# Earlier loading of the rotary inputs (positions, frequencies, sign) and a new order for the background work that runs beside the first attention head's projections

A Trainium2 kernel in Tile, reviewed for correctness before it was run.

## The reference

~~~python
import math
import jax
import jax.numpy as jnp
from jax import lax
import numpy as np
D_MODEL = 2048
BATCH = 1
SEQ = 256
DEPTH = 1
NORM_EPS = 1e-5
DILATED_CONFIGS = ((128, 1), (512, 4), (2048, 16))
N_ATTN_GROUPS = 3
ATTN_HEADS_PER_GROUP = 8
ATTN_HEAD_DIM = 128
ATTN_WIDTH = N_ATTN_GROUPS * ATTN_HEADS_PER_GROUP * ATTN_HEAD_DIM
ATTN_OUT_WIDTH = ATTN_HEADS_PER_GROUP * ATTN_HEAD_DIM
ATTN_BLOCK = 128
ROPE_DIMS = ATTN_HEAD_DIM // 4
ROPE_THETA = 500000.0
SSD_INNER = 2 * D_MODEL
SSD_HEAD_DIM = 64
SSD_HEADS = SSD_INNER // SSD_HEAD_DIM
SSD_GROUPS = 8
SSD_HEADS_PER_GROUP = SSD_HEADS // SSD_GROUPS
SSD_STATE = 128
SSD_CONV = 4
SSD_CHUNK = 128
SSD_CONV_CH = SSD_INNER + 2 * SSD_GROUPS * SSD_STATE
N_BRANCHES = 2
SPLIT_SIZES = (ATTN_WIDTH, ATTN_WIDTH, ATTN_WIDTH, ATTN_OUT_WIDTH, SSD_INNER, SSD_CONV_CH, SSD_HEADS, N_BRANCHES * D_MODEL)
D_IN_PROJ = sum(SPLIT_SIZES)
kernel_name = "hybrid_dilated_attn_ssd_gated_block"
def rms_norm(x, w):
    xf = x.astype(jnp.float32)
    xf = xf * lax.rsqrt(jnp.mean(xf * xf, axis=-1, keepdims=True) + NORM_EPS)
    return (xf * w.astype(jnp.float32)).astype(x.dtype)
def partial_rope(t, positions):
    half = ROPE_DIMS // 2
    inv_freq = ROPE_THETA ** (-jnp.arange(half, dtype=jnp.float32) / half)
    ang = positions.astype(jnp.float32)[..., None] * inv_freq
    cos = jnp.cos(ang)[:, :, None, None, :]
    sin = jnp.sin(ang)[:, :, None, None, :]
    tf = t.astype(jnp.float32)
    x1 = tf[..., :half]
    x2 = tf[..., half:ROPE_DIMS]
    out = jnp.concatenate([x1 * cos - x2 * sin, x2 * cos + x1 * sin, tf[..., ROPE_DIMS:]], axis=-1)
    return out.astype(t.dtype)
def dilated_group_attention(q, k, v, window, dilation):
    b, s, h, e = q.shape
    n_sub = window // dilation
    blk = ATTN_BLOCK
    span = dilation * blk
    sp = -(-s // span) * span
    nb = sp // span
    def to_blocks(t):
        t = jnp.pad(t, ((0, 0), (0, sp - s), (0, 0), (0, 0)))
        t = t.reshape(b, nb * blk, dilation, h, e).transpose(0, 2, 1, 3, 4)
        return t.reshape(b, dilation, nb, blk, h, e)
    def with_prev_block(t):
        prev = jnp.pad(t[:, :, :-1], ((0, 0), (0, 0), (1, 0), (0, 0), (0, 0), (0, 0)))
        return jnp.concatenate([prev, t], axis=3)
    qb = to_blocks(q)
    kc = with_prev_block(to_blocks(k))
    vc = with_prev_block(to_blocks(v))
    scale = ATTN_HEAD_DIM ** -0.5
    scores = jnp.einsum("brnqhe,brnkhe->brnhqk", qb, kc).astype(jnp.float32) * scale
    qi = jnp.arange(blk)[:, None]
    ki = jnp.arange(2 * blk)[None, :]
    dist = qi + blk - ki
    band = (dist >= 0) & (dist <= n_sub)
    has_prev = (jnp.arange(nb)[:, None, None] > 0) | (ki >= blk)[None]
    valid = band[None] & has_prev
    scores = jnp.where(valid[None, None, :, None], scores, -jnp.inf)
    m = jnp.max(scores, axis=-1, keepdims=True)
    p = jnp.exp(scores - m)
    den = jnp.sum(p, axis=-1)
    o = jnp.einsum("brnhqk,brnkhe->brnqhe", p, vc.astype(jnp.float32)) / jnp.swapaxes(den, -1, -2)[..., None]
    lse = jnp.swapaxes(m[..., 0] + jnp.log(den), -1, -2)
    def from_blocks(t):
        tail = t.shape[5:]
        t = t.reshape((b, dilation, nb * blk, h) + tail)
        t = jnp.moveaxis(t, 1, 2).reshape((b, sp, h) + tail)
        return t[:, :s]
    return from_blocks(o), from_blocks(lse)
def dilated_mixture_attention(q, k, v):
    b, s = q.shape[:2]
    outs, lses = [], []
    for g, (window, dilation) in enumerate(DILATED_CONFIGS):
        o, l = dilated_group_attention(q[:, :, g], k[:, :, g], v[:, :, g], window, dilation)
        outs.append(o)
        lses.append(l)
    w = jax.nn.softmax(jnp.stack(lses, axis=0), axis=0)
    out = jnp.sum(w[..., None] * jnp.stack(outs, axis=0), axis=0)
    return out.reshape(b, s, ATTN_OUT_WIDTH)
def causal_depthwise_conv(x, w, bias):
    y = lax.conv_general_dilated(
        x, w[:, None, :].astype(x.dtype), window_strides=(1,), padding=[(SSD_CONV - 1, 0)],
        dimension_numbers=("NWC", "WIO", "NWC"), feature_group_count=x.shape[-1])
    return y + bias.astype(x.dtype)
def segsum_exp(a):
    cs = jnp.cumsum(a, axis=-1)
    diff = cs[..., :, None] - cs[..., None, :]
    l = a.shape[-1]
    mask = jnp.tril(jnp.ones((l, l), dtype=bool))
    return jnp.exp(jnp.where(mask, diff, -jnp.inf))
def ssd_mixer(xbc, z, dt_raw, conv_w, conv_b, dt_bias, a_log, d_skip, norm_w):
    b, s, _ = xbc.shape
    G, J, P, N, L = SSD_GROUPS, SSD_HEADS_PER_GROUP, SSD_HEAD_DIM, SSD_STATE, SSD_CHUNK
    c = s // L
    xbc = jax.nn.silu(causal_depthwise_conv(xbc, conv_w, conv_b)).astype(jnp.float32)
    xs, bm, cm = jnp.split(xbc, [SSD_INNER, SSD_INNER + G * N], axis=-1)
    xs = xs.reshape(b, c, L, G, J, P)
    bm = bm.reshape(b, c, L, G, N)
    cm = cm.reshape(b, c, L, G, N)
    dt = jax.nn.softplus(dt_raw.astype(jnp.float32) + dt_bias.astype(jnp.float32)).reshape(b, c, L, G, J)
    a = -jnp.exp(a_log.astype(jnp.float32)).reshape(G, J)
    xdt = xs * dt[..., None]
    da = jnp.transpose(dt * a, (0, 1, 3, 4, 2))
    cs = jnp.cumsum(da, axis=-1)
    decay_in = segsum_exp(da)
    cb = jnp.einsum("bclgn,bcsgn->bcgls", cm, bm)
    y_diag = jnp.einsum("bcgls,bcgjls,bcsgjp->bclgjp", cb, decay_in, xdt)
    decay_to_end = jnp.exp(cs[..., -1:] - cs)
    chunk_states = jnp.einsum("bclgn,bcgjl,bclgjp->bcgjpn", bm, decay_to_end, xdt)
    chunk_decay = jnp.exp(cs[..., -1])
    def step(state, inp):
        decay, st = inp
        return state * decay[..., None, None] + st, state
    init = jnp.zeros((b, G, J, P, N), jnp.float32)
    _, prev = lax.scan(step, init, (jnp.moveaxis(chunk_decay, 1, 0), jnp.moveaxis(chunk_states, 1, 0)))
    prev = jnp.moveaxis(prev, 0, 1)
    y_off = jnp.einsum("bclgn,bcgjpn,bcgjl->bclgjp", cm, prev, jnp.exp(cs))
    y = y_diag + y_off + xs * d_skip.astype(jnp.float32).reshape(G, J, 1)
    y = y.reshape(b, s, SSD_INNER) * jax.nn.silu(z.astype(jnp.float32))
    return rms_norm(y, norm_w)
def setup_inputs(seed: int = 0) -> dict:
    key = jax.random.key(seed)
    ks = jax.random.split(key, 16)
    f32 = jnp.float32
    x = jax.random.normal(ks[0], (BATCH, SEQ, D_MODEL), f32)
    positions = (jnp.arange(SEQ, dtype=jnp.int32)[None, :]
                 + jax.random.randint(ks[1], (BATCH, 1), 0, 4096, dtype=jnp.int32))
    norm_w = 1.0 + 0.02 * jax.random.normal(ks[2], (DEPTH, D_MODEL), f32)
    w_in = jax.random.normal(ks[3], (DEPTH, D_MODEL, D_IN_PROJ), f32) * D_MODEL ** -0.5
    conv_w = jax.random.normal(ks[4], (DEPTH, SSD_CONV, SSD_CONV_CH), f32) * SSD_CONV ** -0.5
    conv_b = 0.02 * jax.random.normal(ks[5], (DEPTH, SSD_CONV_CH), f32)
    dt0 = jnp.exp(jax.random.uniform(ks[6], (DEPTH, SSD_HEADS), f32, math.log(1e-3), math.log(1e-1)))
    dt_bias = dt0 + jnp.log(-jnp.expm1(-dt0))
    a_log = jnp.log(jax.random.uniform(ks[7], (DEPTH, SSD_HEADS), f32, 1.0, 16.0))
    d_skip = 1.0 + 0.02 * jax.random.normal(ks[8], (DEPTH, SSD_HEADS), f32)
    ssd_norm_w = 1.0 + 0.02 * jax.random.normal(ks[9], (DEPTH, SSD_INNER), f32)
    w_attn_br = jax.random.normal(ks[10], (DEPTH, ATTN_OUT_WIDTH, D_MODEL), f32) * ATTN_OUT_WIDTH ** -0.5
    w_ssd_br = jax.random.normal(ks[11], (DEPTH, SSD_INNER, D_MODEL), f32) * SSD_INNER ** -0.5
    gate_b = 0.02 * jax.random.normal(ks[12], (DEPTH, N_BRANCHES, D_MODEL), f32)
    w_out = jax.random.normal(ks[13], (DEPTH, D_MODEL, D_MODEL), f32) * D_MODEL ** -0.5
    final_norm_w = 1.0 + 0.02 * jax.random.normal(ks[14], (D_MODEL,), f32)
    return {"x": x, "positions": positions, "norm_w": norm_w, "w_in": w_in, "conv_w": conv_w,
            "conv_b": conv_b, "dt_bias": dt_bias, "a_log": a_log, "d_skip": d_skip,
            "ssd_norm_w": ssd_norm_w, "w_attn_br": w_attn_br, "w_ssd_br": w_ssd_br,
            "gate_b": gate_b, "w_out": w_out, "final_norm_w": final_norm_w}
def reference(x, positions, norm_w, w_in, conv_w, conv_b, dt_bias, a_log, d_skip, ssd_norm_w,
              w_attn_br, w_ssd_br, gate_b, w_out, final_norm_w):
    b, s, _ = x.shape
    split_idx = [int(v) for v in np.cumsum(SPLIT_SIZES)[:-1]]
    h = x
    for layer in range(DEPTH):
        xn = rms_norm(h, norm_w[layer])
        proj = xn @ w_in[layer]
        q, k, v, z_attn, z_ssd, xbc, dt_raw, gate_logits = jnp.split(proj, split_idx, axis=-1)
        grp = (b, s, N_ATTN_GROUPS, ATTN_HEADS_PER_GROUP, ATTN_HEAD_DIM)
        q = partial_rope(q.reshape(grp), positions)
        k = partial_rope(k.reshape(grp), positions)
        v = v.reshape(grp)
        attn = dilated_mixture_attention(q, k, v)
        y_attn = (attn * jax.nn.silu(z_attn.astype(jnp.float32))).astype(x.dtype) @ w_attn_br[layer]
        ssd = ssd_mixer(xbc, z_ssd, dt_raw, conv_w[layer], conv_b[layer], dt_bias[layer],
                        a_log[layer], d_skip[layer], ssd_norm_w[layer])
        y_ssd = ssd.astype(x.dtype) @ w_ssd_br[layer]
        gates = jax.nn.sigmoid(gate_logits.reshape(b, s, N_BRANCHES, D_MODEL) + gate_b[layer])
        merged = gates[:, :, 0] * y_attn + gates[:, :, 1] * y_ssd
        h = h + merged @ w_out[layer]
    return rms_norm(h, final_norm_w)
_drawn_inputs = setup_inputs
def setup_inputs(seed=0):
    import zlib
    import numpy as np
    out = dict(_drawn_inputs(seed))
    spreads = {}
    factors = {'norm_w': 3.643,
     'conv_b': 15.256,
     'd_skip': 64.0,
     'ssd_norm_w': 28.891,
     'gate_b': 8.0,
     'final_norm_w': 7.75}
    for name, (base, spread) in spreads.items():
        noise = np.random.default_rng([zlib.crc32(name.encode()), seed]).standard_normal(out[name].shape)
        drawn = base * np.exp(spread * noise) if base else spread * noise
        out[name] = jnp.asarray(drawn.astype(out[name].dtype))
    for name, factor in factors.items():
        out[name] = (out[name] * factor).astype(out[name].dtype)
    return out
~~~

## The kernel before

This version passed the check below.

~~~python
import math
from contextlib import ExitStack
import numpy as np
import concourse.bacc as bacc
import concourse.bass as bass
import concourse.tile as tile
from concourse import mybir
from concourse.bass_utils import run_bass_kernel_spmd
from concourse.masks import make_identity
from concourse._compat import with_exitstack
F32 = mybir.dt.float32
FR = mybir.dt.float32r
BF = mybir.dt.bfloat16
I32 = mybir.dt.int32
AF = mybir.ActivationFunctionType
OP = mybir.AluOpType
PSUM = bass.MemoryType.PSUM
P = 128
S = 256
DM = 2048
KT = DM // P
HEADS = 8
NG = 3
HD = 128
GROUPS = 8
GH = 8
SSD_HEADS = GROUPS * GH
ROT = 32
CONV = 4
EPS = 1e-5
SCALE = HD ** -0.5
NEG = -1e30
C1 = 6.28125
C2 = 1.93500518798828125e-3
C3 = 3.0133989639580249786376953125e-07
C4 = 2.0 * math.pi - C1 - C2 - C3
ROUND = 12582912.0
PI_LOW = 3.1415925
HALF = 2048.0
WARM = 16
@with_exitstack
def block_kernel(ctx: ExitStack, tc: tile.TileContext, a: dict, out: bass.AP):
    nc = tc.nc
    act, dve, pe, sp, pool = nc.scalar, nc.vector, nc.tensor, nc.sync, nc.gpsimd
    consts = ctx.enter_context(tc.tile_pool(name="consts", bufs=1))
    big = ctx.enter_context(tc.tile_pool(name="big", bufs=1))
    wts = ctx.enter_context(tc.tile_pool(name="wts", bufs=2))
    work = ctx.enter_context(tc.tile_pool(name="work", bufs=1))
    psum = ctx.enter_context(tc.tile_pool(name="psum", bufs=1, space=PSUM))
    cs_dram = nc.dram_tensor("cs_rows", (SSD_HEADS, S), F32, kind="Internal").ap()
    def ps(name, cols, bufs):
        return psum.tile([P, cols], F32, name=name, bufs=bufs)
    def ps_main():
        return ps("mm", 512, 4)
    def ps_tp():
        return ps("tp", 512, 1)
    def ps_o():
        return ps("po", 512, 1)
    def ps_sc():
        return ps("sc", 512, 2)
    def w_tile(name, cols, bufs):
        return work.tile([P, cols], F32, name=name, bufs=bufs)
    def g1():
        return w_tile("g1", 256, 4)
    def s1():
        return w_tile("s1", 256, 3)
    def small(name, eng=pool):
        t = consts.tile(list(a[name].shape), F32, name=name + "_sb")
        eng.dma_start(t, a[name])
        return t
    def every_row(dst, name, eng=pool):
        src = a[name]
        eng.dma_start(dst, bass.AP(tensor=src.tensor, offset=src.offset, ap=[[0, dst.shape[0]], [1, src.shape[1]]]))
    pending = []
    def step(n=2):
        for _ in range(n):
            if pending:
                try:
                    next(pending[0])
                except StopIteration:
                    pending.pop(0)
    def flush():
        while pending:
            step()
    def weights(src, parts=1):
        cols = src.free_size()
        with tc.high_priority(offset=100000):
            raw = wts.tile([P, 1024], F32, name="raw", bufs=5)
            hi = wts.tile([P, 1024], FR, name="hi", bufs=4)
            lo = wts.tile([P, 1024], FR, name="lo", bufs=4)
            for i in range(parts):
                c = slice(i * cols // parts, (i + 1) * cols // parts)
                sp.dma_start(raw[:, c], src[:, c])
                act.copy(hi[:, c], raw[:, c])
                dve.tensor_sub(lo[:, c], raw[:, c], hi[:, c].bitcast(F32))
        return hi, lo
    def project(src, rhs, n=KT):
        step()
        pt = ps_main()
        for k in range(0, n, 2):
            if k % 8 == 0:
                hi, lo = weights(src[:, k:k + 8].rearrange("p k c -> p (k c)"))
            w = [slice((k + i) % 8 * P, ((k + i) % 8 + 1) * P) for i in range(2)]
            for i in range(2):
                pe.matmul(pt, hi[:, w[i]], rhs[:, k + i].rearrange("p a t -> p (a t)"), start=k + i == 0, stop=False)
            for i in range(2):
                pe.matmul(pt[:, :S], lo[:, w[i]], rhs[:, k + i, 0], start=False, stop=k + i == n - 1)
        return pt
    NBK = 512
    def tokens(src, lhs, n=KT):
        po = [ps_main(), ps_main()]
        for kc in range(n // 2):
            if kc % 2 == 0:
                step()
            hi, lo = weights(src[kc])
            for k in range(2):
                kk = kc * 2 + k
                w = slice(k * NBK, (k + 1) * NBK)
                for t in range(2):
                    tk = slice(t * P, (t + 1) * P)
                    pe.matmul(po[t], lhs[:, kk, 0, tk], hi[:, w], start=kk == 0, stop=False)
                    pe.matmul(po[t], lhs[:, kk, 0, tk], lo[:, w], start=False, stop=False)
                    pe.matmul(po[t], lhs[:, kk, 1, tk], hi[:, w], start=False, stop=kk == n - 1)
        return po
    def evac(dst, pt, scale=1.0):
        tmp = g1()
        if scale != 1.0:
            act.mul(tmp, pt[:, S:], scale)
            dve.scalar_tensor_tensor(dst, pt[:, :S], scale, tmp, op0=OP.mult, op1=OP.add)
        else:
            act.copy(tmp, pt[:, S:])
            dve.tensor_add(dst, pt[:, :S], tmp)
    def silu_half(dst, half):
        th = g1()
        act.activation(th, half, AF.Tanh)
        dve.scalar_tensor_tensor(dst, th, 1.0, half, op0=OP.add, op1=OP.mult)
    def split(dst, src):
        act.copy(dst[:, 0], src)
        dve.tensor_sub(dst[:, 1], src, dst[:, 0].bitcast(F32))
    with tc.high_priority(offset=100000):
        nw = small("norm_w", sp)
    ones = consts.tile([P, P], F32, name="ones")
    dve.memset(ones, 1.0)
    with tc.high_priority(offset=100000):
        first = consts.tile([P, 1], F32, name="first")
        act.activation(first, ones[:, :1], AF.Copy)
    ident = consts.tile([P, P], F32, name="ident")
    make_identity(nc, ident)
    warm = ps_main()
    for _ in range(WARM):
        pe.matmul(warm[:, :P], ones, ones, start=True, stop=True)
    xs = big.tile([P, KT, 2, S], FR, name="xs")
    xw = big.tile([P, KT, S], F32, name="xw", tag="ysum")
    xr = big.tile([P, 2, DM], F32, name="xr", tag="oT")
    xu = big.tile([P, KT, 2, S], FR, name="xu", tag="ym")
    def load_x(i):
        k = slice(2 * i, 2 * i + 2)
        with tc.high_priority(offset=100000):
            for part in ((slice(0, 1), slice(1, 2)) if i == 0 else (k,)):
                sp.dma_start(xw[:, part], a["xT"][:, part])
        with tc.high_priority(offset=100000):
            for part in ((slice(0, 1), slice(1, 2)) if i == 0 else (k,)):
                for kk in range(part.start, part.stop):
                    dve.tensor_scalar(xw[:, kk], xw[:, kk], nw[:, kk:kk + 1], None, op0=OP.mult)
                act.copy(xu[:, part, 0], xw[:, part])
                dve.tensor_sub(xu[:, part, 1], xw[:, part], xu[:, part, 0].bitcast(F32))
    def rsqrt_mean(dst, total, n, tmp, tmp2):
        dve.tensor_scalar(tmp, total, 1.0 / n, EPS, op0=OP.mult, op1=OP.add)
        act.activation(tmp2, tmp, AF.Sqrt)
        dve.reciprocal(dst, tmp2)
        dve.tensor_mul(tmp2, tmp, dst)
        dve.scalar_tensor_tensor(tmp2, tmp2, -0.5, dst, op0=OP.mult, op1=OP.mult)
        dve.scalar_tensor_tensor(dst, tmp2, 1.5, dst, op0=OP.add, op1=OP.mult)
    H = SSD_HEADS
    NV = NG * HD
    def apart(v):
        return v.rearrange("p (a h) -> p h a", h=2)
    def value_product(src, rhs, n, before=None):
        pv = [ps_main(), ps_main()]
        for kc in range(8):
            if before is not None:
                before(kc)
            hi, lo = weights(src[kc], 2 if before is not None and kc == 0 else 1)
            for k in range(2):
                kk = kc * 2 + k
                w = slice(k * n, (k + 1) * n)
                x_hi, x_lo = apart(rhs[:, kk, 0]), apart(rhs[:, kk, 1])
                for t in range(2):
                    pe.matmul(pv[t][:, :n], x_hi[:, t], hi[:, w], start=kk == 0, stop=False)
                    pe.matmul(pv[t][:, :n], x_hi[:, t], lo[:, w], start=False, stop=False)
                    pe.matmul(pv[t][:, :n], x_lo[:, t], hi[:, w], start=False, stop=kk == KT - 1)
        return pv
    def values(pv):
        v = w_tile("v", 2 * NV, 1).rearrange("p (t c) -> p t c", t=2)
        for t in range(2):
            act.copy(v[:, t], pv[t][:, :NV])
        return v
    tok = consts.tile([P, 5, H], F32, name="tok")
    dt_b = consts.tile([P, H], F32, name="dt_b")
    a_neg = consts.tile([SSD_HEADS, 1], F32, name="a_neg")
    pv0 = value_product(a["w_v0"], xu, NV + H, before=load_x)
    rcol = work.tile([P, 12], F32, name="rcol")
    xv = w_tile("cb", S + P, 1)[:, :2 * H]
    v0 = w_tile("v", 2 * NV, 1).rearrange("p (t c) -> p t c", t=2)
    def statistics():
        with tc.high_priority(offset=100000):
            for t in range(2):
                sp.dma_start(xr[:, t], a["x"].rearrange("(p h) d -> p h d", h=2)[:, t])
        pool.tensor_copy(dt_b[:, 0:1], xu[:, 12, 1, 0:1].bitcast(F32))
        every_row(dt_b, "dt_bias")
        for t in range(2):
            for i in range(2):
                act.activation(w_tile("eight", DM // 2, 1), xr[:, t, i * 1024:(i + 1) * 1024], AF.Square,
                               accum_out=rcol[:, 6 + 2 * i + t:7 + 2 * i + t])
        dve.tensor_add(rcol[:, 10:12], rcol[:, 6:8], rcol[:, 8:10])
        rsqrt_mean(rcol[:, 0:2], rcol[:, 10:12], DM, rcol[:, 2:4], rcol[:, 4:6])
        for t in range(2):
            act.mul(v0[:, t], pv0[t][:, :NV], rcol[:, t:t + 1])
            dve.scalar_tensor_tensor(xv[:, t * H:(t + 1) * H], pv0[t][:, NV:NV + H], rcol[:, t:t + 1], dt_b,
                                     op0=OP.mult, op1=OP.add)
    rstd = w_tile("prev", 512, 1)[:, :S]
    def rstd_rows():
        t = ps_tp()
        for i in range(2):
            pe.matmul(t[:, i * P:(i + 1) * P], rcol[:, i:i + 1].to_broadcast([P, P]), ident, start=True, stop=True)
        act.copy(apart(rstd), t[:, :S].rearrange("p (h a) -> p h a", h=2))
    def normalize():
        for _ in range(4):
            yield
        for i in range(4):
            k = slice(4 * i, 4 * i + 4)
            dve.tensor_mul(xw[:, k], xw[:, k], rstd[:, None, :].to_broadcast([P, 4, S]))
            act.copy(xs[:, k, 0], xw[:, k])
            dve.tensor_sub(xs[:, k, 1], xw[:, k], xs[:, k, 0].bitcast(F32))
            yield
    scratch = w_tile("four", 4 * S, 1)
    def step_sizes():
        e, r, s2, pol = (scratch[:, i * P:(i + 1) * P] for i in range(4))
        dve.scalar_tensor_tensor(e, xv, -1.0, xv, op0=OP.mult, op1=OP.max)
        act.activation(e, e, AF.Exp, scale=-1.0)
        dve.tensor_scalar(r, e, 2.0, None, op0=OP.add)
        dve.reciprocal(r, r)
        dve.tensor_mul(r, r, e)
        dve.tensor_mul(s2, r, r)
        dve.tensor_scalar(pol, s2, 2.0 / 15.0, None, op0=OP.mult)
        yield
        for n in (13, 11, 9, 7, 5, 3):
            dve.scalar_tensor_tensor(pol, pol, 2.0 / n, s2, op0=OP.add, op1=OP.mult)
        dve.scalar_tensor_tensor(pol, pol, 2.0, r, op0=OP.add, op1=OP.mult)
        dve.scalar_tensor_tensor(e, xv, 0.0, pol, op0=OP.max, op1=OP.add)
        act.activation(a_neg, a_neg, AF.Exp)
        dve.tensor_scalar(a_neg, a_neg, -1.0, None, op0=OP.mult)
        yield
    def decay_sums():
        e = scratch[:, :P]
        dp = ps_tp()
        for t in range(2):
            pe.transpose(dp[:H, t * P:(t + 1) * P], e[:, t * H:(t + 1) * H], ident)
        dt, cs, da = (scratch[:H, P + i * S:P + (i + 1) * S] for i in range(3))
        ex = scratch[:H, 7 * P:]
        act.copy(apart(dt), dp[:H, :S].rearrange("p (h a) -> p h a", h=2))
        yield
        dve.tensor_scalar(da, dt, a_neg, None, op0=OP.mult)
        for c in range(2):
            ch = slice(c * P, (c + 1) * P)
            dve.tensor_tensor_scan(cs[:, ch], ones[:H], da[:, ch], 0.0, op0=OP.mult, op1=OP.add)
        pool.dma_start(cs_dram, cs)
        dve.tensor_scalar(ex, cs[:, :P], -1.0, cs[:, P - 1:P], op0=OP.mult, op1=OP.add)
        yield
        yield
        yield
        t = ps_tp()
        for i, src in enumerate((dt[:, :P], dt[:, P:], cs[:, :P], cs[:, P:], ex)):
            pe.transpose(t[:, i * H:(i + 1) * H], src, ident[:H, :H])
        act.copy(tok, t[:, :5 * H].rearrange("p (i h) -> p i h", h=H))
        yield
    def room(name):
        return consts.tile(list(a[name].shape), F32, name=name + "_sb")
    freq, sign, tri, conv_w, conv_b, d_col, ssd_nw = late = [
        room(n) for n in ("inv_freq", "sign", "tri", "conv_w", "conv_b", "d_col", "ssd_norm_w")]
    mask = consts.tile([P, 2 * 512], BF, name="mask")
    def after_start(t):
        pool.tensor_copy(t, rcol[:t.shape[0], 0:1])
    def constants():
        mask_f = w_tile("cme", GH * P, 1)
        after_start(a_neg)
        pool.dma_start(a_neg, a["a_log"])
        for t in (conv_w[:, 0, 0:1], mask_f[:, 0:1], *(t[:, 0:1] for t in late if t is not conv_w)):
            after_start(t)
        for t, n in zip(late, ("inv_freq", "sign", "tri", "conv_w", "conv_b", "d_col", "ssd_norm_w")):
            pool.dma_start(t, a[n])
        pool.dma_start(mask_f, a["mask"])
        yield
        act.mul(conv_w, conv_w, 0.5)
        act.mul(conv_b, conv_b, 0.5)
        act.copy(mask, mask_f)
        yield
    cosb = consts.tile([ROT, S], F32, name="cosb")
    sinb = consts.tile([ROT, S], F32, name="sinb")
    def angles():
        pi = work.tile([ROT, S], I32, name="pos_i", tag="za")
        after_start(pi[:, 0:1])
        every_row(pi, "pos")
        ang, n, nh = (s1()[:ROT] for _ in range(3))
        dve.tensor_scalar(ang, pi, freq, None, op0=OP.mult)
        dve.tensor_scalar(n, ang, 1.0 / (2.0 * math.pi), ROUND, op0=OP.mult, op1=OP.add)
        dve.tensor_scalar(n, n, ROUND, None, op0=OP.subtract)
        dve.tensor_scalar(nh, n, 1.0 / HALF, ROUND, op0=OP.mult, op1=OP.add)
        dve.tensor_scalar(nh, nh, ROUND, HALF, op0=OP.subtract, op1=OP.mult)
        dve.tensor_sub(n, n, nh)
        yield
        for c in (C1, C2, C3, C4):
            dve.scalar_tensor_tensor(ang, nh, -c, ang, op0=OP.mult, op1=OP.add)
            dve.scalar_tensor_tensor(ang, n, -c, ang, op0=OP.mult, op1=OP.add)
        dve.tensor_scalar(ang, ang, PI_LOW, -PI_LOW, op0=OP.min, op1=OP.max)
        act.activation(sinb, ang, AF.Sin)
        act.activation(cosb, ang, AF.Sin, scale=0.5)
        dve.tensor_scalar(sinb, sinb, sign, None, op0=OP.mult)
        dve.tensor_mul(cosb, cosb, cosb)
        dve.tensor_scalar(cosb, cosb, -2.0, 1.0, op0=OP.mult, op1=OP.add)
        yield
    sq_sum = consts.tile([P, S], F32, name="sq_sum")
    def ssd_stream(g):
        xbc = w_tile("six", 6 * S, 2).rearrange("p (i t) -> p i t", t=S)
        for i in range(6):
            ct = g * 4 + i if i < 4 else 32 + (i - 4) * GROUPS + g
            pt = project(a["w_xbc"][ct], xs)
            xc = work.tile([P, S + CONV - 1], F32, name="xc", bufs=2)
            dve.memset(xc[:, :CONV - 1], 0.0)
            evac(xc[:, CONV - 1:], pt)
            acc = g1()
            act.activation(acc, xc[:, CONV - 1:], AF.Identity, bias=conv_b[:, ct:ct + 1],
                           scale=conv_w[:, ct, CONV - 1:CONV])
            for j in range(CONV - 1):
                dve.scalar_tensor_tensor(acc, xc[:, j:j + S], conv_w[:, ct, j:j + 1], acc,
                                         op0=OP.mult, op1=OP.add)
            silu_half(xbc[:, i], acc)
        if g:
            flush()
        zs = w_tile("four", 4 * S, 1).rearrange("p (i t) -> p i t", t=S)
        for i in range(4):
            pt = project(a["w_z"][8 + g * 4 + i], xs)
            zh = g1()
            evac(zh, pt, scale=0.5)
            silu_half(zs[:, i], zh)
        return xbc, zs
    def ssd_side(g, xbc, zs):
        hs = slice(g * GH, (g + 1) * GH)
        b, c = xbc[:, 4], xbc[:, 5]
        csb = w_tile("eight", GH * S, 1).rearrange("p (j t) -> p j t", t=S)
        pool.dma_start(csb, bass.AP(tensor=cs_dram.tensor, offset=cs_dram.offset + g * GH * S,
                                    ap=[[0, P], [S, GH], [1, S]]))
        cb_ps = ps_o()
        pe.matmul(cb_ps[:, :S], b[:, :P], c, start=True, stop=True)
        pe.matmul(cb_ps[:, S:S + P], b[:, P:], c[:, P:], start=True, stop=True)
        cb = w_tile("cb", S + P, 1)
        dve.tensor_mul(cb[:, :P], cb_ps[:, :P], tri)
        dve.tensor_mul(cb[:, S:], cb_ps[:, S:S + P], tri)
        act.copy(cb[:, P:S], cb_ps[:, P:S])
        yield
        xdt = w_tile("xdt", 2 * 512, 1).rearrange("p (c f) -> p c f", c=2)
        m1 = w_tile("cme", GH * P, 1).rearrange("p (j l) -> p j l", l=P)
        def steps_in(ch):
            t = ps_tp()
            for i in range(4):
                pe.transpose(t[:, i * P:(i + 1) * P], xbc[:, i, ch * P:(ch + 1) * P], ident)
            dve.tensor_mul(xdt[:, ch].rearrange("p (j e) -> p j e", e=64), t.rearrange("p (j e) -> p j e", e=64),
                           tok[:, ch, hs, None].to_broadcast([P, GH, 64]))
        def decays(dst, src, col, lo):
            for j in range(GH):
                bias = tok[:, col, g * GH + j:g * GH + j + 1]
                if col == 4:
                    act.activation(dst[:, j], src[:, j], AF.Exp, bias=bias)
                else:
                    act.activation(dst[:, j], src[:, j], AF.Relu, bias=bias, scale=-1.0)
            if col != 4:
                act.activation(dst, dst, AF.Exp, scale=-1.0)
            dve.tensor_mul(dst, dst, cb[:, None, lo:lo + P].to_broadcast([P, GH, P]))
        steps_in(0)
        yield
        decays(m1, csb[:, :, P:], 3, S)
        yield
        steps_in(1)
        yield
        decays(csb[:, :, :P], csb[:, :, :P], 2, 0)
        yield
        decays(csb[:, :, P:], csb[:, :, P:], 4, P)
        yield
        for _ in range(2 if g else 4):
            yield
        for i in range(4):
            y = ps_o() if i % 2 else ps_sc()
            for ch in range(2):
                for h in range(2):
                    j = 2 * i + h
                    e = slice(j * 64, (j + 1) * 64)
                    rows = slice(h * 64, (h + 1) * 64)
                    if ch == 0:
                        pe.matmul(y[rows, :S], xdt[:, 0, e], csb[:, j], start=True, stop=False)
                    else:
                        pe.matmul(y[rows, P:S], xdt[:, 1, e], m1[:, j], start=False, stop=True)
            ct = g * 4 + i
            yz = s1()
            dve.scalar_tensor_tensor(yz, xbc[:, i], d_col[:, ct:ct + 1], y[:, :S], op0=OP.mult, op1=OP.add)
            dve.tensor_mul(yz, yz, zs[:, i])
            if ct == 0:
                act.activation(sq_sum, yz, AF.Square)
            else:
                q = s1()
                act.activation(q, yz, AF.Square)
                dve.tensor_add(sq_sum, sq_sum, q)
            dst = ym[:, ct % KT]
            act.mul(dst[:, 0], yz, ssd_nw[:, ct:ct + 1])
            dve.scalar_tensor_tensor(dst[:, 1], yz, ssd_nw[:, ct:ct + 1], dst[:, 0].bitcast(F32),
                                     op0=OP.mult, op1=OP.subtract)
            yield
    swap = [(i + ROT // 2) % ROT for i in range(ROT)]
    def head_stream(h):
        src = xs if h else xu
        qk = w_tile("six", 6 * S, 2).rearrange("p (i t) -> p i t", t=S)
        waiting = []
        for g in range(NG):
            for i, base in ((g, 0), (NG + g, NG * HEADS)):
                waiting.append((qk[:, i], project(a["w_qk"][base + g * HEADS + h], src)))
                if h == 0 and i == 0:
                    statistics()
                    continue
                if h == 0 and i == NG:
                    rstd_rows()
                for dst, pt in waiting:
                    dst = dst.rearrange("p (h a) -> p h a", h=2)
                    tmp = g1()
                    act.copy(tmp, pt[:, S:])
                    if h:
                        dve.tensor_add(dst, apart(pt[:, :S]), apart(tmp))
                    else:
                        dve.tensor_add(tmp, pt[:, :S], tmp)
                        dve.tensor_mul(dst, apart(tmp), apart(rstd))
                waiting = []
        flush()
        zh = g1()
        evac(zh, project(a["w_z"][h], src), scale=0.5)
        if h == 0:
            dve.tensor_mul(zh, zh, rstd)
        za = w_tile("za", S, 1)
        silu_half(za, zh)
        v = v0 if h == 0 else values(value_product(a["w_v"][h - 1], xs, NV))
        return qk, za, v
    def head_side(h, qk, za, v):
        both = w_tile("eight", GH * S, 1)
        sw = both[:ROT, :6 * S].rearrange("p (i t) -> p i t", t=S)
        rot = qk[:ROT]
        dve.stream_shuffle(sw, rot, swap)
        dve.tensor_mul(sw, sw, sinb[:, None, :].to_broadcast([ROT, 6, S]))
        dve.tensor_mul(rot, rot, cosb[:, None, :].to_broadcast([ROT, 6, S]))
        dve.tensor_add(rot, rot, sw)
        for _ in range(5 if h else 8):
            yield
        probs = w_tile("cme", 2 * 512, 1)
        pT = w_tile("xdt", 2 * 512, 1)
        o = ps_o()
        for t in range(2):
            tk = slice(t * P, (t + 1) * P)
            sc = ps_sc()
            pe.matmul(sc[:, :S], qk[:, 0, tk], qk[:, NG], start=True, stop=True)
            for g in (1, 2):
                pe.matmul(sc[:, (g + 1) * P:(g + 2) * P], qk[:, g, tk], qk[:, NG + g, tk], start=True, stop=True)
            p = probs[:, t * 512:(t + 1) * 512]
            st = work.tile([P, 4], F32, name="st", bufs=2)
            dve.tensor_tensor_reduce(p, sc, mask[:, t * 512:(t + 1) * 512], -SCALE, 3e38, op0=OP.add, op1=OP.min,
                                     accum_out=st[:, 0:1])
            act.activation(p, p, AF.Exp, bias=st[:, 0:1], scale=-1.0, accum_out=st[:, 1:2])
            dve.reciprocal(st[:, 2:3], st[:, 1:2])
            dve.tensor_scalar(p, p, st[:, 2:3], None, op0=OP.mult)
            yield
            yield
        for t in range(2):
            p = probs[:, t * 512:(t + 1) * 512]
            tp = ps_tp()
            for i in range(4):
                pe.transpose(tp[:, i * P:(i + 1) * P], p[:, i * P:(i + 1) * P], ident)
            pt = pT[:, t * 512:(t + 1) * 512]
            act.copy(pt, tp)
            yield
        yield
        for t in range(2):
            for i, (kt, g) in enumerate(((0, 0), (1, 0), (t, 1), (t, 2))):
                pe.matmul(o[:, t * P:(t + 1) * P], v[:, kt, g * HD:(g + 1) * HD],
                          pT[:, t * 512 + i * P:t * 512 + (i + 1) * P], start=i == 0, stop=i == 3)
        oz = s1()
        dve.tensor_mul(apart(oz), o[:, :S].rearrange("p (h a) -> p h a", h=2), apart(za))
        split(oT[:, h], oz)
        yield
    def ssd_project(half):
        for nb in range(4):
            po = tokens(a["w_ssd"][half, nb], ym)
            for t in range(2):
                dst = ysum[:, t, nb * NBK:(nb + 1) * NBK]
                if half:
                    dve.tensor_add(dst, dst, po[t])
                else:
                    act.copy(dst, po[t])
    def run_ssd(g):
        pending.append(ssd_side(g, *ssd_stream(g)))
    def run_head(h):
        pending.append(head_side(h, *head_stream(h)))
    pending += [normalize(), constants(), angles()]
    first_head = head_stream(0)
    oT = big.tile([P, HEADS, 2, S], FR, name="oT", tag="oT")
    pending.append(head_side(0, *first_head))
    pending.append(step_sizes())
    run_head(1)
    pending.insert(0, decay_sums())
    ysum = big.tile([P, 2, DM], F32, name="ysum", tag="ysum")
    ym = big.tile([P, KT, 2, S], FR, name="ym", tag="ym")
    for g in range(4):
        run_ssd(g)
    for h in range(2, 4):
        run_head(h)
    ssd_project(0)
    flush()
    for g in range(4, 8):
        run_ssd(g)
    for h in range(4, 8):
        run_head(h)
    rs = consts.tile([P, 6], F32, name="rs")
    tot2 = ps_o()
    for t in range(2):
        pe.matmul(tot2[:, t:t + 1], sq_sum[:, t * P:(t + 1) * P], ones[:, :1], start=True, stop=True)
    rsqrt_mean(rs[:, 0:2], tot2[:, 0:2], 2 * DM, rs[:, 2:4], rs[:, 4:6])
    ssd_project(1)
    merged = big.tile([P, KT, 2, S], FR, name="merged", tag="ym")
    def merge_side(nb, th, pa):
        m = w_tile("xdt", 2 * NBK, 1).rearrange("p (t c) -> p t c", t=2)
        for t in range(2):
            ys = ysum[:, t, nb * NBK:(nb + 1) * NBK]
            dve.scalar_tensor_tensor(m[:, t], th[0][:, t], 1.0, pa[t], op0=OP.add, op1=OP.mult)
            dve.scalar_tensor_tensor(ys, th[1][:, t], 1.0, ys, op0=OP.add, op1=OP.mult)
            dve.scalar_tensor_tensor(m[:, t], ys, rs[:, t:t + 1], m[:, t], op0=OP.mult, op1=OP.add)
        yield
        yield
        for t in range(2):
            tp = ps_tp() if t else ps_o()
            for i in range(4):
                pe.transpose(tp[:, i * P:(i + 1) * P], m[:, t, i * P:(i + 1) * P], ident)
            tp = tp.rearrange("p (i c) -> p i c", i=4)
            hi, lo = (merged[:, nb * 4:nb * 4 + 4, j, t * P:(t + 1) * P] for j in range(2))
            act.mul(hi, tp, 0.5)
            dve.scalar_tensor_tensor(lo, tp, 0.5, hi.bitcast(F32), op0=OP.mult, op1=OP.subtract)
        yield
    for nb in range(4):
        gb = w_tile("cme", 2 * NBK, 1).rearrange("p (b c) -> p b c", b=2)
        src = a["gate_b"]
        pool.dma_start(gb, bass.AP(tensor=src.tensor, offset=src.offset + nb * NBK, ap=[[0, P], [DM, 2], [1, NBK]]))
        th = [w_tile(n, 2 * NBK, 2 if n == "six" else 1).rearrange("p (t c) -> p t c", t=2) for n in ("six", "four")]
        for br in range(2):
            po = tokens(a["w_gate"][br, nb], xs)
            for t in range(2):
                dve.tensor_add(th[br][:, t], po[t], gb[:, br])
                act.activation(th[br][:, t], th[br][:, t], AF.Tanh, scale=0.5)
        pa = tokens(a["w_attn"][nb], oT, HEADS)
        pending.append(merge_side(nb, th, pa))
    fw = w_tile("eight", DM, 1)
    every_row(fw, "final_norm_w")
    hres = big.tile([P, 2, DM], F32, name="hres", tag="ysum")
    ss = consts.tile([P, 2, 10], F32, name="ss")
    NB = 5
    edges = [0, 512, 1024, 1536, 1792, 2048]
    def out_block(nb, t, pt, xres):
        cols = slice(edges[nb], edges[nb + 1])
        n = cols.stop - cols.start
        dve.tensor_add(hres[:, t, cols], pt[:, :n], xres[:, t, :n])
        sqt = w_tile("prev", 512, 1)
        act.activation(sqt[:, :n], hres[:, t, cols], AF.Square, accum_out=ss[:, t, nb:nb + 1])
        dve.tensor_mul(hres[:, t, cols], hres[:, t, cols], fw[:, cols])
    def out_norm(t):
        rsqrt_mean(ss[:, t, 6:7], ss[:, t, 5:6], DM, ss[:, t, 7:8], ss[:, t, 8:9])
        for i in range(4):
            cols = slice(i * 512, (i + 1) * 512)
            if i % 2:
                act.mul(hres[:, t, cols], hres[:, t, cols], ss[:, t, 6:7])
            else:
                dve.tensor_scalar(hres[:, t, cols], hres[:, t, cols], ss[:, t, 6:7], None, op0=OP.mult)
            sp.dma_start(out[t * P:(t + 1) * P, cols], hres[:, t, cols])
    def residual(nb):
        n = edges[nb + 1] - edges[nb]
        xres = w_tile("cme", 4 * S, 1).rearrange("p (t c) -> p t c", t=2)
        pool.dma_start(xres[:, :, :n], a["x"].rearrange("(t p) d -> p t d", p=P)[:, :, edges[nb]:edges[nb + 1]])
        return xres
    for nb in range(NB - 1):
        n = edges[nb + 1] - edges[nb]
        xres = residual(nb)
        po = [ps_main(), ps_main()]
        per = 1024 // n
        for kk in range(KT):
            if nb == 0 and kk % 2 == 0:
                flush() if kk >= 10 else step()
            if kk % per == 0:
                hi, lo = weights(a[f"w_out{nb}"][kk // per])
            w = slice(kk % per * n, (kk % per + 1) * n)
            for t in range(2):
                tk = slice(t * P, (t + 1) * P)
                pe.matmul(po[t][:, :n], merged[:, kk, 0, tk], hi[:, w], start=kk == 0, stop=False)
                pe.matmul(po[t][:, :n], merged[:, kk, 0, tk], lo[:, w], start=False, stop=False)
                pe.matmul(po[t][:, :n], merged[:, kk, 1, tk], hi[:, w], start=False, stop=kk == KT - 1)
        for t in range(2):
            out_block(nb, t, po[t], xres)
    nb = NB - 1
    n = edges[nb + 1] - edges[nb]
    xres = residual(nb)
    wl = big.tile([P, 2, KT, n], FR, name="wl", tag="xs")
    for i in range(4):
        raw = wts.tile([P, 1024], F32, name="raw", bufs=5)
        sp.dma_start(raw, a[f"w_out{nb}"][i])
        k = slice(4 * i, 4 * i + 4)
        r3 = raw.rearrange("p (k c) -> p k c", k=4)
        act.copy(wl[:, 0, k], r3)
        dve.tensor_sub(wl[:, 1, k], r3, wl[:, 0, k].bitcast(F32))
    for t in range(2):
        tk = slice(t * P, (t + 1) * P)
        pt = ps_main()
        for kk in range(KT):
            pe.matmul(pt[:, :n], merged[:, kk, 0, tk], wl[:, 0, kk], start=kk == 0, stop=False)
            pe.matmul(pt[:, :n], merged[:, kk, 0, tk], wl[:, 1, kk], start=False, stop=False)
            pe.matmul(pt[:, :n], merged[:, kk, 1, tk], wl[:, 0, kk], start=False, stop=kk == KT - 1)
        out_block(nb, t, pt, xres)
        dve.tensor_reduce(ss[:, t, 5:6], ss[:, t, :NB], axis=mybir.AxisListType.X, op=OP.add)
        out_norm(t)
def layouts(x, positions, norm_w, w_in, conv_w, conv_b, dt_bias, a_log, d_skip, ssd_norm_w,
            w_attn_br, w_ssd_br, gate_b, w_out, final_norm_w):
    c = np.ascontiguousarray
    x, w = np.asarray(x)[0], np.asarray(w_in)[0]
    def blocks(cols):
        return c(cols.reshape(KT, P, -1, P).transpose(2, 1, 0, 3))
    def wide(cols):
        return c(cols.reshape(-1, 2, P, cols.shape[1] // 512, 512).transpose(3, 0, 2, 1, 4)
                 .reshape(cols.shape[1] // 512, -1, P, 1024))
    sizes = (3072, 3072, 3072, 1024, 4096, 6144, SSD_HEADS, 2 * DM)
    q0, k0, v0, za0, zs0, xbc0, dt0, g0 = np.cumsum((0,) + sizes[:-1]).tolist()
    wv = w[:, v0:za0].reshape(8, 2, P, NG, HEADS, HD).transpose(4, 0, 2, 1, 3, 5).reshape(HEADS, 8, P, 2, NG * HD)
    wdt = w[:, dt0:g0].reshape(8, 2, P, SSD_HEADS).transpose(0, 2, 1, 3)
    def per_channel(v):
        return c(np.asarray(v).reshape(-1, P).T)
    key = np.arange(P)
    order = np.arange(S).reshape(-1, 2).T.reshape(-1)
    def mask(half):
        t = order[half * P:(half + 1) * P]
        d = t[:, None] - order[None, :]
        e = t[:, None] - t[None, :]
        rows = [np.where((d >= 0) & (d <= 128), 0.0, NEG)]
        rows += [np.where((e >= 0) & (e % dil == 0), 0.0, NEG) for dil in (4, 16)]
        return np.concatenate(rows, 1).astype(np.float32)
    half = ROT // 2
    freq = (500000.0 ** (-np.arange(half) / half)).astype(np.float32)
    wo = np.asarray(w_out)[0]
    edges = [0, 512, 1024, 1536, 1792, 2048]
    blocks_out = {}
    for i in range(5):
        n = edges[i + 1] - edges[i]
        blocks_out[f"w_out{i}"] = c(wo[:, edges[i]:edges[i + 1]].reshape(-1, 1024 // n, P, n).transpose(0, 2, 1, 3)
                                    .reshape(-1, P, 1024))
    return {
        **blocks_out,
        "xT": c(x.T.reshape(KT, P, S).transpose(1, 0, 2)),
        "x": c(x),
        "pos": c(np.asarray(positions).reshape(1, S)[:, order]),
        "norm_w": per_channel(np.asarray(norm_w)[0]),
        "w_qk": blocks(w[:, q0:v0]),
        "w_v0": c(np.concatenate([wv[0], wdt], -1).reshape(8, P, -1)),
        "w_v": c(wv[1:].reshape(HEADS - 1, 8, P, -1)),
        "w_z": blocks(w[:, za0:xbc0]),
        "w_xbc": blocks(w[:, xbc0:dt0]),
        "w_gate": wide(w[:, g0:]).reshape(2, 4, 8, P, 1024),
        "conv_w": c(np.asarray(conv_w)[0].reshape(CONV, -1, P).transpose(2, 1, 0)),
        "conv_b": per_channel(np.asarray(conv_b)[0]),
        "dt_bias": np.asarray(dt_bias).reshape(1, -1),
        "a_log": np.asarray(a_log).reshape(-1, 1),
        "d_col": per_channel(np.repeat(np.asarray(d_skip)[0], 64)),
        "ssd_norm_w": per_channel(np.asarray(ssd_norm_w)[0]),
        "w_attn": wide(np.asarray(w_attn_br)[0]),
        "w_ssd": np.stack([wide(half) for half in np.asarray(w_ssd_br)[0].reshape(2, DM, DM)]),
        "gate_b": np.asarray(gate_b).reshape(1, 2 * DM),
        "final_norm_w": np.asarray(final_norm_w).reshape(1, DM),
        "tri": (key[None, :] >= key[:, None]).astype(np.float32),
        "mask": np.concatenate([mask(0), mask(1)], 1),
        "inv_freq": np.concatenate([freq, freq])[:, None].astype(np.float32),
        "sign": np.repeat(np.array([-1.0, 1.0], np.float32), half)[:, None],
    }
def build(arrays):
    nc = bacc.Bacc("TRN2", target_bir_lowering=False, num_devices=1)
    a = {n: nc.dram_tensor(n, v.shape, mybir.dt.from_np(v.dtype), kind="ExternalInput").ap()
         for n, v in arrays.items()}
    out = nc.dram_tensor("out", (S, DM), F32, kind="ExternalOutput").ap()
    with tile.TileContext(nc) as tc:
        block_kernel(tc, a, out)
    return nc
def kernel(**inputs):
    arrays = layouts(**inputs)
    nc = build(arrays)
    r = run_bass_kernel_spmd(nc, [arrays], core_ids=[0])
    return np.asarray(r.results[0]["out"]).reshape(1, S, DM)
~~~

## The change

The rotary angle tables and the normalised activations should be ready sooner, so that less work is left to the flush at the end of the first head's stream. The small loads of `inv_freq`, `sign` and `pos` move out of `constants()` and `angles()` into `statistics()`, where each is released by a one-element copy from an early tile of `xu` and no longer waits for `rcol`. `angles()` goes to the front of the pending list. It takes three turns there, so `normalize()` drops from four idle turns to one and its first multiply still follows `rstd_rows()`.

~~~diff
--- before.py
+++ after.py
@@ -201,13 +201,23 @@
     pv0 = value_product(a["w_v0"], xu, NV + H, before=load_x)
     rcol = work.tile([P, 12], F32, name="rcol")
     xv = w_tile("cb", S + P, 1)[:, :2 * H]
     v0 = w_tile("v", 2 * NV, 1).rearrange("p (t c) -> p t c", t=2)
+    def room(name):
+        return consts.tile(list(a[name].shape), F32, name=name + "_sb")
+    freq, sign, tri, conv_w, conv_b, d_col, ssd_nw = late = [
+        room(n) for n in ("inv_freq", "sign", "tri", "conv_w", "conv_b", "d_col", "ssd_norm_w")]
+    pos_i = work.tile([ROT, S], I32, name="pos_i", tag="za")
     def statistics():
         with tc.high_priority(offset=100000):
             for t in range(2):
                 sp.dma_start(xr[:, t], a["x"].rearrange("(p h) d -> p h d", h=2)[:, t])
-        pool.tensor_copy(dt_b[:, 0:1], xu[:, 12, 1, 0:1].bitcast(F32))
+        for t, n in ((freq, "inv_freq"), (sign, "sign")):
+            pool.tensor_copy(t, xu[:ROT, 4, 1, 0:1].bitcast(F32))
+            pool.dma_start(t, a[n])
+        pool.tensor_copy(pos_i[:, 0:1], xu[:ROT, 4, 1, 0:1].bitcast(F32))
+        every_row(pos_i, "pos")
+        pool.tensor_copy(dt_b[:, 0:1], xu[:, 4, 1, 0:1].bitcast(F32))
         every_row(dt_b, "dt_bias")
         for t in range(2):
             for i in range(2):
                 act.activation(w_tile("eight", DM // 2, 1), xr[:, t, i * 1024:(i + 1) * 1024], AF.Square,
@@ -224,10 +234,9 @@
         for i in range(2):
             pe.matmul(t[:, i * P:(i + 1) * P], rcol[:, i:i + 1].to_broadcast([P, P]), ident, start=True, stop=True)
         act.copy(apart(rstd), t[:, :S].rearrange("p (h a) -> p h a", h=2))
     def normalize():
-        for _ in range(4):
-            yield
+        yield
         for i in range(4):
             k = slice(4 * i, 4 * i + 4)
             dve.tensor_mul(xw[:, k], xw[:, k], rstd[:, None, :].to_broadcast([P, 4, S]))
             act.copy(xs[:, k, 0], xw[:, k])
@@ -273,22 +282,18 @@
         for i, src in enumerate((dt[:, :P], dt[:, P:], cs[:, :P], cs[:, P:], ex)):
             pe.transpose(t[:, i * H:(i + 1) * H], src, ident[:H, :H])
         act.copy(tok, t[:, :5 * H].rearrange("p (i h) -> p i h", h=H))
         yield
-    def room(name):
-        return consts.tile(list(a[name].shape), F32, name=name + "_sb")
-    freq, sign, tri, conv_w, conv_b, d_col, ssd_nw = late = [
-        room(n) for n in ("inv_freq", "sign", "tri", "conv_w", "conv_b", "d_col", "ssd_norm_w")]
     mask = consts.tile([P, 2 * 512], BF, name="mask")
     def after_start(t):
         pool.tensor_copy(t, rcol[:t.shape[0], 0:1])
     def constants():
         mask_f = w_tile("cme", GH * P, 1)
         after_start(a_neg)
         pool.dma_start(a_neg, a["a_log"])
-        for t in (conv_w[:, 0, 0:1], mask_f[:, 0:1], *(t[:, 0:1] for t in late if t is not conv_w)):
+        for t in (conv_w[:, 0, 0:1], mask_f[:, 0:1], *(t[:, 0:1] for t in (tri, conv_b, d_col, ssd_nw))):
             after_start(t)
-        for t, n in zip(late, ("inv_freq", "sign", "tri", "conv_w", "conv_b", "d_col", "ssd_norm_w")):
+        for t, n in zip(late[2:], ("tri", "conv_w", "conv_b", "d_col", "ssd_norm_w")):
             pool.dma_start(t, a[n])
         pool.dma_start(mask_f, a["mask"])
         yield
         act.mul(conv_w, conv_w, 0.5)
@@ -297,13 +302,10 @@
         yield
     cosb = consts.tile([ROT, S], F32, name="cosb")
     sinb = consts.tile([ROT, S], F32, name="sinb")
     def angles():
-        pi = work.tile([ROT, S], I32, name="pos_i", tag="za")
-        after_start(pi[:, 0:1])
-        every_row(pi, "pos")
         ang, n, nh = (s1()[:ROT] for _ in range(3))
-        dve.tensor_scalar(ang, pi, freq, None, op0=OP.mult)
+        dve.tensor_scalar(ang, pos_i, freq, None, op0=OP.mult)
         dve.tensor_scalar(n, ang, 1.0 / (2.0 * math.pi), ROUND, op0=OP.mult, op1=OP.add)
         dve.tensor_scalar(n, n, ROUND, None, op0=OP.subtract)
         dve.tensor_scalar(nh, n, 1.0 / HALF, ROUND, op0=OP.mult, op1=OP.add)
         dve.tensor_scalar(nh, nh, ROUND, HALF, op0=OP.subtract, op1=OP.mult)
@@ -503,9 +505,9 @@
     def run_ssd(g):
         pending.append(ssd_side(g, *ssd_stream(g)))
     def run_head(h):
         pending.append(head_side(h, *head_stream(h)))
-    pending += [normalize(), constants(), angles()]
+    pending += [angles(), normalize(), constants()]
     first_head = head_stream(0)
     oT = big.tile([P, HEADS, 2, S], FR, name="oT", tag="oT")
     pending.append(head_side(0, *first_head))
     pending.append(step_sizes())
~~~

## The check

The check is the build for the chip, then a run in the instruction-level simulator with its race detector on. The run must end, and the outputs must be finite and agree with the reference within bounds. The ways it can end:

A. it passes
B. a data race: two accesses to the same memory (SBUF, PSUM or DRAM) that nothing orders, a PSUM bank conflict among them
C. a semaphore race: a wait that different increments can meet, or an increment or clear that is not ordered with a wait and can change what the wait sees
D. deadlock or hang: instructions wait on each other for ever, whether the build finds the cycle, the simulator stops, or the run times out
E. NaN or inf turns up in an output or on the way
F. wrong values: finite, but they differ from the reference by more than the check allows
G. a read of memory that was never written or still holds another tile's data, or an access out of bounds
H. the build refuses the kernel: no space, an operand or instruction that the hardware rules do not allow, or a check of the builder such as low-precision accumulation
I. the chip stops the program with an error

## The review, before the run

**Order in which the code issues work (least trust).** Dependencies between tiles follow the order in which instructions are issued, so each generator turn has to be placed exactly. The list is now `pending += [angles(), normalize(), constants()]`, and `head_stream(0)` follows. `project` begins with `step()`, which takes two turns. No earlier call steps the list, because `value_product` has no `step()`.

- Project 1 (g=0, i=0), turn 1: `angles()` runs to its first `yield`. This issues `dve.tensor_scalar(ang, pos_i, freq, None, op0=OP.mult)` and the range reduction.
- Project 1, turn 2: `angles()` runs to its second `yield`. This issues both `AF.Sin` activations, `dve.tensor_scalar(sinb, sinb, sign, ...)` and the `cosb` arithmetic.
- Only after project 1 returns does `if h == 0 and i == 0: statistics()` run. It issues the first and only writes of `freq`, `sign` and `pos_i`: the `pool.tensor_copy` touches, `pool.dma_start(t, a[n])` and `every_row(pos_i, "pos")`.

All of `angles()` is therefore issued before any write of its three inputs. There is no earlier writer, so no read-after-write edge can exist. The only edge is the reverse one, with the loads waiting for the reads.

`room(...)` and `work.tile(... tag="za")` only declare the tiles. `freq` and `sign` have their own slots in `consts`, and `pos_i` is the first tile of tag `za`, so nothing else has filled those bytes. The first DVE operation reads never-written memory, which the simulator holds as NaN.

The old version was safe. `angles()` was last in the list, issued its own `every_row(pi, "pos")` before the multiply, and ran after `constants()` had loaded `freq` and `sign`.

Nothing downstream repairs this. `sinb` and `cosb` are computed once and used by every `head_side`. If the run went on, all rotary rows would be spoiled.

**Turn count for `normalize()`: safe.** Project 2 spends one turn on the StopIteration of `angles()` and one on the single idle `yield`. `rstd_rows()` follows project 2. Project 3 issues the first multiply by `rstd`, so three turns plus one replace the old four. The author's arithmetic holds for `rstd` but was not applied to the inputs of `angles()`.

**`constants()`: safe.** Its first turn falls in project 5, after `statistics()` has written `rcol`. `late[2:]` pairs with the five remaining names in order. The touch list covers `tri`, `conv_w`, `conv_b`, `d_col`, `ssd_nw` and `mask_f`. `a_neg` keeps its own touch, and `step_sizes()` uses it later.

**Touch copies in `statistics()`: safe.** `xu[:, 4, 1]` is written by `load_x(2)`, inside `value_product`. The `[ROT, 1]` shapes match `inv_freq` and `sign`. The copy into the int32 `pos_i` column is overwritten by the full-row DMA, and that write-after-write pair on one tile is ordered.

**Slots: safe.** Tag `za` has one slot. `pos_i` is last accessed in `statistics()`, and the `za` tile of head 0 is first written after `flush()`. The three `s1` tiles fit three slots, and no other `s1` user is live then.

**PSUM: unchanged.** `mm` uses four banks, `tp` and `po` one each, and `sc` two, for eight in all. `pv0` holds two `mm` banks until `statistics()`, while project 1 takes a third.

**Numerics.** The range-reduction formulas are unchanged, so correct inputs would give the same tables.

**How it shows.** The likeliest report is the uninitialised read at `ang`. It could instead appear as a NaN, or as a builder complaint about a tile read before its first write.

Chances: A 2%, B 1%, C 1%, D 3%, E 11%, F 3%, G 69%, H 9%, I 1%.

Forecast: G

## The result

The version read memory that it had not written, or went out of bounds.

~~~text
RuntimeError: Attempt to read data for sbuf tensor pos_i_307 (id: 51) accessed memory that's uninitialized
~~~

## The repair

A later version passed the same check. Against the failing version:

~~~diff
--- before.py
+++ after.py
@@ -212,11 +212,11 @@
             for t in range(2):
                 sp.dma_start(xr[:, t], a["x"].rearrange("(p h) d -> p h d", h=2)[:, t])
         for t, n in ((freq, "inv_freq"), (sign, "sign")):
-            pool.tensor_copy(t, xu[:ROT, 4, 1, 0:1].bitcast(F32))
+            pool.tensor_copy(t, xu[:ROT, 12, 1, 0:1].bitcast(F32))
             pool.dma_start(t, a[n])
-        pool.tensor_copy(pos_i[:, 0:1], xu[:ROT, 4, 1, 0:1].bitcast(F32))
+        pool.tensor_copy(pos_i[:, 0:1], xu[:ROT, 12, 1, 0:1].bitcast(F32))
         every_row(pos_i, "pos")
-        pool.tensor_copy(dt_b[:, 0:1], xu[:, 4, 1, 0:1].bitcast(F32))
+        pool.tensor_copy(dt_b[:, 0:1], xu[:, 12, 1, 0:1].bitcast(F32))
         every_row(dt_b, "dt_bias")
         for t in range(2):
             for i in range(2):
@@ -235,7 +235,8 @@
             pe.matmul(t[:, i * P:(i + 1) * P], rcol[:, i:i + 1].to_broadcast([P, P]), ident, start=True, stop=True)
         act.copy(apart(rstd), t[:, :S].rearrange("p (h a) -> p h a", h=2))
     def normalize():
-        yield
+        for _ in range(2):
+            yield
         for i in range(4):
             k = slice(4 * i, 4 * i + 4)
             dve.tensor_mul(xw[:, k], xw[:, k], rstd[:, None, :].to_broadcast([P, 4, S]))
@@ -310,7 +311,6 @@
         dve.tensor_scalar(nh, n, 1.0 / HALF, ROUND, op0=OP.mult, op1=OP.add)
         dve.tensor_scalar(nh, nh, ROUND, HALF, op0=OP.subtract, op1=OP.mult)
         dve.tensor_sub(n, n, nh)
-        yield
         for c in (C1, C2, C3, C4):
             dve.scalar_tensor_tensor(ang, nh, -c, ang, op0=OP.mult, op1=OP.add)
             dve.scalar_tensor_tensor(ang, n, -c, ang, op0=OP.mult, op1=OP.add)
@@ -426,6 +426,7 @@
                 waiting.append((qk[:, i], project(a["w_qk"][base + g * HEADS + h], src)))
                 if h == 0 and i == 0:
                     statistics()
+                    pending.insert(0, angles())
                     continue
                 if h == 0 and i == NG:
                     rstd_rows()
@@ -506,7 +507,7 @@
         pending.append(ssd_side(g, *ssd_stream(g)))
     def run_head(h):
         pending.append(head_side(h, *head_stream(h)))
-    pending += [angles(), normalize(), constants()]
+    pending += [normalize(), constants()]
     first_head = head_stream(0)
     oT = big.tile([P, HEADS, 2, S], FR, name="oT", tag="oT")
     pending.append(head_side(0, *first_head))
~~~

## Which parts matter

Each of these was run through the same check:

- the repair without its part at lines 215 to 219 (from `pool.tensor_copy(t, xu[:ROT, 4, 1, 0:1].bitcast(F32))`) of the failing version: passed the check
- the repair without its part at lines 313 to 313 (from `yield`) of the failing version: passed the check
- only the part of the repair at lines 509 to 509 (from `pending += [angles(), normalize(), constants()]`) of the failing version: was refused by the build ("  line 701, in kernel: nc = build(arrays) /   line 696, in build: with tile.TileContext(nc) as tc:")
- the repair without its part at lines 238 to 238 (from `yield`) of the failing version: read memory that it had not written, or went out of bounds ("RuntimeError: Attempt to read data for sbuf tensor prev_308 (id: 52) accessed memory that's uninitialized")
- the repair without its part at lines 429 to 429 (from `continue`) of the failing version: was refused by the build ("  line 701, in kernel: nc = build(arrays) /   line 696, in build: with tile.TileContext(nc) as tc:")
- only the part of the repair at lines 215 to 219 (from `pool.tensor_copy(t, xu[:ROT, 4, 1, 0:1].bitcast(F32))`) of the failing version: read memory that it had not written, or went out of bounds, as before

## Why

**The fault.** The failing version issues every read of the rotary inputs before any write of them. The new order `pending += [angles(), normalize(), constants()]` puts `angles()` at the front. The loads of `freq`, `sign` and `pos_i` have moved into `statistics()`.

`project` begins with `step()`, which takes two turns, each of the generator then at the front. `value_product` does not step, so the first project of `head_stream(0)` (g=0, i=0) takes the first two turns.

- Turn 1 issues `dve.tensor_scalar(ang, pos_i, freq, None, op0=OP.mult)` and the first part of the range reduction (`n` and `nh`).
- Turn 2 issues the subtractions with `C1` to `C4`, the sines, the multiply by `sign` and the `cosb` arithmetic.
- Only after that project returns does `statistics()` run, with `pool.dma_start(t, a[n])` and `every_row(pos_i, "pos")`.

Tile tracks dependencies in the order of issue, so no write precedes the multiply and nothing makes it wait for the load. The simulator reports exactly this operand: "sbuf tensor pos_i_307 (id: 51) accessed memory that's uninitialized". `freq` is an unwritten operand of the same instruction.

**What cures it.** Three parts work together.

- Line 509 takes `angles()` out of the starting list.
- Line 429 adds `pending.insert(0, angles())` directly after `statistics()`. The reads are now issued after the loads, so the read-after-write edges exist. This is a cure and does not merely silence the check.
- Line 238 gives `normalize()` two idle turns. With `angles()` gone from the front, project 1 spends its two turns on `normalize()`. With a single `yield`, the second turn would issue the first multiply by `rstd`, before `rstd_rows()`, which follows project 2. The run without this part shows it: it stops on `prev_308`, and `rstd` is the tile of tag `prev`.

In the repair, project 1 spends the two idle turns. Project 2 spends one turn on `angles()` and one on its StopIteration. Project 3 issues the first multiply, after `rstd_rows()`.

**What does not matter.** The touches from `xu[..., 12, ...]` in place of `xu[..., 4, ...]` (lines 215 to 219) are not needed: the repair without them passed, and alone they left the fault as it was. Removing the middle `yield` of `angles()` (line 313) is not needed either. With it kept, `angles()` uses both turns of project 2, and project 3 spends one turn on StopIteration before `normalize()` multiplies. That run passed. Leaving out both of these parts at once was not run.

**What is not settled.** The repair without line 429, and line 509 alone, were both refused at `with tile.TileContext(nc) as tc:`. In both, `angles()` is never scheduled, so `sinb` and `cosb` have readers and no writer. That is the likely ground, but the printed text is cut before the reason. Both variants also issue a multiply by `rstd` before `rstd_rows()`, so they do not isolate one cause.

## On a chip

The code says that it would do harm: nothing orders the multiply after the loads, so `ang` would be formed from whatever bytes lay in those slots, and the resulting `sinb` and `cosb` serve every `head_side`. The likely outcome is wrong rotary rows without an error, but nothing shown tells what those bytes would be or that the chip would object.

## The review in hindsight

The review named the right letter and the right instruction. The deciding step was to count generator turns: project 1 takes two turns through `step()`, both go to `angles()`, and `statistics()` runs only afterwards. Its remark that the three-turns-plus-one arithmetic "holds for `rstd`" also agrees with the code, though no printed run tested it alone. When the repair took `angles()` off the front and line 238 was left out, the same kind of fault appeared on `prev_308`.

Its forecast of the symptom, an uninitialised read at `ang`, matches the message, which names the `pos_i` operand of that instruction. The 9% kept for a builder complaint was not needed here: the build accepted a tile whose reads are issued before its first write. One slip has no bearing on the outcome: the review puts the whole range reduction in turn 1, but the subtractions with `C1` to `C4` come after the first `yield`, in turn 2.

## What to carry to other kernels

When background work is driven by generators, write out which turn falls in which call, and compare the place where each instruction is issued with the place where its inputs are written. A dependency tracker that follows the order of issue cannot order a read after a write that is issued later. When a load moves out of its consumer, or the list of pending work is reordered, recount every generator in the list: changing one can shift the others, as the run that stopped on `prev_308` shows. A build that succeeds does not prove that each tile is written before it is read.
